# A change to a kernel

A Trainium2 kernel in Tile. Each change is traced through the code before it is run; then its result is given, and at the end why.

## The inputs

From the reference program:

~~~python
D_MODEL = 1024
BATCH = 1
SEQ = 512
DEPTH = 2
MLA_HEADS = 4
MLA_Q_LORA = 384
MLA_KV_LORA = 256
MLA_NOPE_DIM = 128
MLA_ROPE_DIM = 64
MLA_V_DIM = 128
MLA_WIDTH = MLA_HEADS * MLA_V_DIM
ROPE_THETA = 10000.0
Q_BLOCK = 128
MLSTM_HEADS = 4
MLSTM_HEAD_DIM = 64
MLSTM_WIDTH = MLSTM_HEADS * MLSTM_HEAD_DIM
MLSTM_CONV = 5
MLSTM_CHUNK = 64
FNET_GROUPS = 4
FNET_GROUP_DIM = 64
FNET_WIDTH = FNET_GROUPS * FNET_GROUP_DIM
MIX_WIDTH = MLA_WIDTH + MLSTM_WIDTH + FNET_WIDTH
IN_SPLITS = (MLA_Q_LORA, MLA_KV_LORA, MLA_ROPE_DIM, MLSTM_WIDTH, MLSTM_WIDTH, MLSTM_WIDTH, 4 * MLSTM_HEADS, FNET_WIDTH)
D_IN = MLA_Q_LORA + MLA_KV_LORA + MLA_ROPE_DIM + 3 * MLSTM_WIDTH + 4 * MLSTM_HEADS + FNET_WIDTH
D_FF = 2816
PLE_DIM = 256
EPS = 1e-6
kernel_name = 'hybrid_mla_mlstm_fnet_macaron_encoder'
~~~

The reference program's inputs, by name, type and shape:

~~~text
x: float32 [1, 512, 1024]
p: float32 [2, 1, 512, 256]
positions: int32 [1, 512]
ffn1_norm: float32 [2, 1024]
ffn1_w_gate: float32 [2, 1024, 2816]
ffn1_w_up: float32 [2, 1024, 2816]
ffn1_w_down: float32 [2, 2816, 1024]
mix_norm: float32 [2, 1024]
w_in: float32 [2, 1024, 1744]
mla_q_norm: float32 [2, 384]
mla_w_uq: float32 [2, 384, 768]
mla_kv_norm: float32 [2, 256]
mla_w_ukv: float32 [2, 256, 1024]
mlstm_conv_w: float32 [2, 5, 256]
mlstm_conv_b: float32 [2, 256]
mlstm_w_q: float32 [2, 4, 64, 64]
mlstm_w_k: float32 [2, 4, 64, 64]
mlstm_i_bias: float32 [2, 2, 4]
mlstm_f_bias: float32 [2, 2, 4]
mlstm_head_norm: float32 [2, 256]
mlstm_skip: float32 [2, 256]
fnet_w: float32 [2, 4, 64, 64]
fnet_b: float32 [2, 256]
w_out: float32 [2, 1024, 1024]
ffn2_norm: float32 [2, 1024]
ffn2_w_gate: float32 [2, 1024, 2816]
ffn2_w_up: float32 [2, 1024, 2816]
ffn2_w_down: float32 [2, 2816, 1024]
ple_gate_norm: float32 [2, 1024]
ple_w_gate: float32 [2, 1024, 1024]
ple_w_proj: float32 [2, 256, 1024]
ple_post_norm: float32 [2, 1024]
final_norm: float32 [1024]
~~~

## The kernel

This version passes the check below. Parts that the changes do not touch are left out, as marked.

~~~python
import math
from contextlib import ExitStack
import numpy as np
import concourse.bass as bass
import concourse.tile as tile
from concourse import mybir
from concourse._compat import with_exitstack
F32 = mybir.dt.float32
F32R = mybir.dt.float32r
I32 = mybir.dt.int32
AF = mybir.ActivationFunctionType
ALU = mybir.AluOpType
AX = mybir.AxisListType
P = 128
L = 2
D = 1024
T = 512
NT = T // P
NK = D // P
DFF = 2816
NF = DFF // P
QL = 384
KVL = 256
NH = 4
PLE = 256
EPS = 1e-6
HALF = T // 2
LEAD = 5
NB = HALF + 2
CHUNK = 8 * P
MLA_SCALE = (128 + 64) ** -0.5
_G = {}
# ... lines 33 to 37 left out
GW = _off
NG = L * GW + 8
C_ID = 0
C_ID2 = C_ID + P
C_DFT = C_ID2 + 64
C_INV = C_DFT + 2 * P
C_SGN = C_INV + 1
C_N = C_SGN + 1
TWO_PI = 2.0 * math.pi
# ... lines 47 to 49 left out
CH = {}
_n = 0
def _chunks(name, count):
    global _n
    CH[name] = _n
    _n += count
_chunks("f1gu", 2 * NF)
_chunks("f1d", NF)
_chunks("inN", 3)
_chunks("inT", 10)
_chunks("inF", 2)
_chunks("small", 1)
_chunks("ukvv", 1)
_chunks("uqr", 2)
_chunks("ukq", NH)
_chunks("out", 8)
_chunks("f2gu", 2 * NF)
_chunks("f2d", NF)
_chunks("proj", 2)
_chunks("gate", 8)
NCH = _n
@with_exitstack
def trunk(ctx: ExitStack, tc, xT, pT, pos, W, gains, cst, dftc, out):
    nc = tc.nc
    pools = lambda name, bufs, **kw: ctx.enter_context(tc.tile_pool(name=name, bufs=bufs, **kw))
# ... lines 75 to 77 left out
    wp = pools("wp", 3)
    sp = pools("sp", 2)
    ps = pools("ps", 4, space=bass.MemoryType.PSUM)
    def bank(tag="ps"):
        return ps.tile([P, T], F32, tag=tag, name=tag)
    mm = nc.tensor.matmul
    V, S, G = nc.vector, nc.scalar, nc.gpsimd
    gv = cp.tile([P, NG], F32, name="gv")
    nc.gpsimd.dma_start(gv, gains)
    cs = cp.tile([P, C_N], F32, name="cs")
    ident = cs[:, C_ID:C_ID + P]
    ones = cp.tile([P, 1], F32, name="ones")
    V.memset(ones, 1.0)
    onesr = cp.tile([P, 1], F32R, name="onesr")
    S.copy(onesr, ones)
    ident2 = cp.tile([P, 64], F32R, name="ident2")
    def late_constants():
        S.copy(ident2, cs[:, C_ID2:C_ID2 + 64])
    def gcol(l, name, i=0):
        o, _ = _G[name]
        c = l * GW + o + i
        return gv[:, c:c + 1]
    def lo_of(lo, x, hi):
        V.tensor_tensor(lo, x, hi.bitcast(F32), op=ALU.subtract)
    def split(hi, lo, x):
        S.copy(hi, x)
        lo_of(lo, x, hi)
    ahead = {}
    def stream(l, c, width=CHUNK):
        if (l, c) in ahead:
            return ahead.pop((l, c))
        raw = wp.tile([P, width], F32, tag="wraw", name="wraw", bufs=2)
        nc.sync.dma_start(raw, W[l, c, :, 0:width])
        hi = wp.tile([P, width], F32R, tag="whi", name="whi")
        lo = wp.tile([P, width], F32R, tag="wlo", name="wlo")
        split(hi, lo, raw)
        return hi, lo
    def stream_pieces(l, c, n):
        raw = wp.tile([P, CHUNK], F32, tag="wraw", name="wraw", bufs=2)
        hi = wp.tile([P, CHUNK], F32R, tag="whi", name="whi")
        lo = wp.tile([P, CHUNK], F32R, tag="wlo", name="wlo")
        for i in range(n):
            b = slice(i * CHUNK // n, (i + 1) * CHUNK // n)
            nc.sync.dma_start(raw[:, b], W[l, c, :, b])
            split(hi[:, b], lo[:, b], raw[:, b])
            yield hi, lo
    def mm3(o, wh, wl, xh, xl, first, last):
        mm(o, wh, xh, start=first, stop=False)
        mm(o, wh, xl, start=False, stop=False)
        mm(o, wl, xh, start=False, stop=last)
    def rsqrt(y, v, n):
        s = sp.tile([P, n], I32, tag="rs_i", name="rs_i")
        V.tensor_single_scalar(s, v.bitcast(I32), 1, op=ALU.arith_shift_right)
        g = sp.tile([P, n], I32, tag="rs_g", name="rs_g")
        V.tensor_scalar(g, s, -1.0, 1597463007.0, op0=ALU.mult, op1=ALU.add)
        g = g.bitcast(F32)
        for i in range(3):
            a = sp.tile([P, n], F32, tag="rs_a", name="rs_a")
            V.scalar_tensor_tensor(a, g, -0.5, g, op0=ALU.mult, op1=ALU.mult)
            V.tensor_tensor(a, a, v, op=ALU.mult)
            t = y if i == 2 else sp.tile([P, n], F32, tag="rs_y", name="rs_y")
            V.scalar_tensor_tensor(t, a, 1.5, g, op0=ALU.add, op1=ALU.mult)
            g = t
    class Norm:
        def __init__(self, n):
            self.n, self.acc = n, None
        def add(self, x):
            if self.acc is None:
                self.acc = sp.tile([P, T], F32, tag="sqacc", name="sqacc")
                S.activation(self.acc, x, AF.Square)
            else:
                sq = sp.tile([P, T], F32, tag="sq", name="sq", bufs=1)
                S.activation(sq, x, AF.Square)
                V.tensor_tensor(self.acc, self.acc, sq, op=ALU.add)
        def tok(self, by=None):
            pt = bank("pm")
            for c in range(NT):
                mm(pt[:, c:c + 1], self.acc[:, c * P:(c + 1) * P], ones, start=True, stop=True)
            var = sp.tile([P, NT], F32, tag="var", name="var")
            r = sp.tile([P, NT], F32, tag="rtok", name="rtok", bufs=4)
            if by is None:
                V.tensor_scalar(var, pt[:, 0:NT], 1.0 / self.n, EPS, op0=ALU.mult, op1=ALU.add)
            else:
                V.scalar_tensor_tensor(var, pt[:, 0:NT], 1.0 / self.n, by, op0=ALU.mult, op1=ALU.mult)
                V.tensor_tensor(var, var, by, op=ALU.mult)
                V.tensor_scalar(var, var, EPS, None, op0=ALU.add)
            rsqrt(r, var, NT)
            if by is not None:
                V.tensor_tensor(r, r, by, op=ALU.mult)
            return r
        def wide(self, pool):
            def tile(tag, dt=F32):
                return pool.tile([P, T], dt, tag=tag, name=tag, bufs=1)
            hi, lo = tile("nhi", F32R), tile("nlo", F32R)
            split(hi, lo, self.acc)
            pt = bank("pm")
            mm(pt, onesr.to_broadcast([P, P]), hi, start=True, stop=False)
            mm(pt, onesr.to_broadcast([P, P]), lo, start=False, stop=True)
            v, a = tile("nv"), tile("na")
            V.tensor_scalar(v, pt, 1.0 / self.n, EPS, op0=ALU.mult, op1=ALU.add)
            rb = sp.tile([P, T], F32, tag="rbc", name="rbc", bufs=3)
            g = rb.bitcast(I32)
            V.tensor_single_scalar(a.bitcast(I32), v.bitcast(I32), 1, op=ALU.arith_shift_right)
            V.tensor_scalar(g, a.bitcast(I32), -1.0, 1597463007.0, op0=ALU.mult, op1=ALU.add)
            for _ in range(3):
                V.scalar_tensor_tensor(a, rb, -0.5, rb, op0=ALU.mult, op1=ALU.mult)
                V.tensor_tensor(a, a, v, op=ALU.mult)
                V.scalar_tensor_tensor(rb, a, 1.5, rb, op0=ALU.add, op1=ALU.mult)
            return rb
        def bc(self, r, scale=1.0):
            pb = bank("pm")
            for c in range(NT):
                nc.tensor.transpose(pb[:, c * P:(c + 1) * P], r[:, c:c + 1].to_broadcast([P, P]), ident)
            rb = sp.tile([P, T], F32, tag="rbc", name="rbc", bufs=3)
            S.activation(rb, pb, AF.Copy, scale=scale)
            return rb
    cosT = cp.tile([P, T], F32, name="cosT")
    sinT = cp.tile([P, T], F32, name="sinT")
    def rope_tables():
        def tile(tag, dt=F32, bufs=None):
            return sp.tile([P, T], dt, tag=tag, name="rope", bufs=bufs)
        pi = tile("sq", I32, 1)
        nc.scalar.dma_start(pi, pos)
        r = tile("rbc", bufs=3)
        V.tensor_copy(r, pi)
        V.tensor_scalar(r, r, cs[:, C_INV:C_INV + 1], None, op0=ALU.mult)
        k = tile("rbc", bufs=3)
        V.tensor_scalar(k, r, 1.0 / TWO_PI, None, op0=ALU.mult)
        big = 1.5 * 2.0 ** 23
        V.tensor_scalar(k, k, big, None, op0=ALU.add)
        V.tensor_scalar(k, k, -big, None, op0=ALU.add)
        k1 = tile("sqacc")
        big1 = 1.5 * 2.0 ** 34
        V.tensor_scalar(k1, k, big1, None, op0=ALU.add)
        V.tensor_scalar(k1, k1, -big1, None, op0=ALU.add)
        k0 = tile("sqacc")
        V.tensor_tensor(k0, k, k1, op=ALU.subtract)
        for m, cc in ((k1, _c1), (k0, _c1), (k1, _c2), (k0, _c2), (k, _c3)):
            V.scalar_tensor_tensor(r, m, -cc, r, op0=ALU.mult, op1=ALU.add)
        V.tensor_scalar(r, r, math.pi, -math.pi, op0=ALU.min, op1=ALU.max)
        sn = tile("sq", bufs=1)
        S.activation(sn, r, AF.Sin)
        S.activation(r, r, AF.Sin, scale=0.5)
        V.tensor_scalar(sinT, sn, cs[:, C_SGN:C_SGN + 1], None, op0=ALU.mult)
        V.tensor_tensor(r, r, r, op=ALU.mult)
        V.tensor_scalar(cosT, r, -2.0, 1.0, op0=ALU.mult, op1=ALU.add)
    h = hp.tile([P, NK, T], F32, name="h")
    class Stage:
        def __init__(self, g):
            self.g, self.norm = g, Norm(D)
            self.hi, self.lo = [None] * NK, [None] * NK
        def chunk(self, m, norm=True):
            xh = xp.tile([P, T], F32R, tag="xh", name="xh", bufs=NK)
            S.activation(xh, h[:, m], AF.Copy, scale=self.g(m))
            xl = xp.tile([P, T], F32R, tag="xl", name="xl", bufs=NK)
            V.scalar_tensor_tensor(xl, h[:, m], self.g(m), xh.bitcast(F32), op0=ALU.mult, op1=ALU.subtract)
            self.hi[m], self.lo[m] = xh, xl
            if norm:
                self.norm.add(h[:, m])
        def tok(self):
            self.rt = self.norm.tok()
        def bc(self):
            self.rb = self.norm.bc(self.rt)
    def blocks(o, hi, lo, st, base=0):
        for k in range(NK):
            b = slice((base + k) * P, (base + k + 1) * P)
            mm3(o, hi[:, b], lo[:, b], st.hi[k], st.lo[k], k == 0, k == NK - 1)
    def ffn(l, cgu, cd, st, nxt, first=False):
        with tc.tile_pool(name="ap", bufs=2) as ap:
            acts, todo = [], []
            ready = 3 if first else 0
            def gated(pg, pu):
                t = ap.tile([P, T], F32, tag="t", name="t")
                V.tensor_tensor(t, pg, st.rb, op=ALU.mult)
                S.activation(t, t, AF.Silu)
                a = ap.tile([P, T], F32, tag="a", name="a")
                V.tensor_tensor(a, pu, t, op=ALU.mult)
                ah = ap.tile([P, T], F32R, tag="ah", name="ah", bufs=NF)
                al = ap.tile([P, T], F32R, tag="al", name="al", bufs=NF)
                split(ah, al, a)
                acts.append((ah, al))
            for f in range(NF):
                ps2 = []
                for i in range(2):
                    wh, wl = stream(l, cgu + 2 * f + i)
                    ps2.append(bank("pm" if i else "ps"))
                    blocks(ps2[i], wh, wl, st)
                    if 2 * f + i == ready:
                        st.rb = st.norm.wide(ap)
                todo.append(ps2)
                if 2 * f + 1 > ready + 1:
                    for x in todo:
                        gated(*x)
                    todo = []
                if first and f == 3:
                    late_constants()
                    rope_tables()
            cur, at = None, -1
            for m in range(NK):
                py = bank("pm" if m % 2 else "ps")
                for f in range(NF):
                    b = m * NF + f
                    if b // 8 != at:
                        at = b // 8
                        cur = stream(l, cd + at)
                    c = slice((b % 8) * P, (b % 8 + 1) * P)
                    mm3(py, cur[0][:, c], cur[1][:, c], acts[f][0], acts[f][1], f == 0, f == NF - 1)
                y = ap.tile([P, T], F32, tag="t", name="t")
                V.tensor_tensor(y, py, st.rb, op=ALU.mult)
                V.scalar_tensor_tensor(h[:, m], y, 0.5, h[:, m], op0=ALU.mult, op1=ALU.add)
                nxt.chunk(m)
    def mix(l, st, nxt):
        with tc.tile_pool(name="mp", bufs=1) as mp, tc.manual_schedule(engines={mybir.EngineType.PE}):
            SLOTS = {"t2": 5, "tm": 3, "w1": 6, "sx": 4, "cx": 4, "m": 8, "hs": 2, "lat": 10}
            def t2(name, tag="t2", dt=F32):
                return mp.tile([P, T], dt, tag=tag, name=name, bufs=SLOTS[tag])
            def pair(name, tag):
                return t2(name + "h", tag, F32R), t2(name + "l", tag, F32R)
            def xpair():
                return (xp.tile([P, T], F32R, tag="xh", name="xh", bufs=NK),
                        xp.tile([P, T], F32R, tag="xl", name="xl", bufs=NK))
            def inT(i, tag="ps"):
                wh, wl = stream(l, CH["inT"] + i)
                pt = bank(tag)
                blocks(pt, wh, wl, st)
                return pt
            ys = [None] * NK
            def tokens(first, n, width, after=()):
                per = -(-NK // n)
                pns = [bank() for _ in range(NT)]
                for k in range(NK):
                    if k % per == 0:
                        wh, wl = stream(l, first + k // per, width * min(per, NK - k))
                    b = slice((k % per) * width, (k % per + 1) * width)
                    for c in range(NT):
                        ts = slice(c * P, (c + 1) * P)
                        xh, xl, pn = st.hi[k][:, ts], st.lo[k][:, ts], pns[c][:, 0:width]
                        mm(pn, xh, wh[:, b], start=k == 0, stop=False)
                        mm(pn, xh, wl[:, b], start=False, stop=False)
                        mm(pn, xl, wh[:, b], start=False, stop=k == NK - 1)
                    if k in after:
                        after[k]()
                return pns
            va = mp.tile([P, NT, NH, 65], F32, name="va")
            V.memset(va[:, :, :, 64:65], 1.0)
            g16 = mp.tile([P, NT, 16], F32, name="g16")
            o = l * GW + _G["ifb"][0]
            pns = tokens(CH["inN"], 3, 272, {3: st.tok, 6: st.bc})
            pmx = [inT(j, "pm") for j in range(2)]
            for c in range(NT):
                V.scalar_tensor_tensor(g16[:, c], pns[c][:, 256:272], st.rt[:, c:c + 1], gv[:, o:o + 16],
                                       op0=ALU.mult, op1=ALU.add)
                S.activation(va[:, c, :, 0:64], pns[c][:, 0:256].rearrange("p (h d) -> p h d", d=64), AF.Copy,
                             scale=st.rt[:, c:c + 1])
            f8 = g16[:, :, 8:16]
            na = mp.tile([P, NT, 8], F32, name="na")
# ... lines 334 to 336 left out
            gp = mp.tile([P, NT, 2, 2, 32], F32, name="gp")
# ... lines 338 to 342 left out
            def row(name):
                return t2(name, "w1")[0:64]
# ... lines 345 to 360 left out
            mprev = mp.tile([64, NT], F32, name="mprev")
# ... lines 362 to 366 left out
            blm = mp.tile([64, NT], F32, name="blm")
            V.tensor_tensor(blm[0:32], b3[0:32, :, P - 1], m3[0:32, :, P - 1], op=ALU.subtract)
            V.tensor_tensor(blm[32:64], b3[32:64, :, 0], m3[32:64, :, 0], op=ALU.subtract)
            dec = mp.tile([64, NT], F32, name="dec")
            V.tensor_tensor(dec, blm, mprev, op=ALU.add)
            S.activation(dec, dec, AF.Exp)
            rhl = mp.tile([P, T], F32R, name="rhl")
# ... lines 374 to 382 left out
            def latent_in(pt, nm, fs, tag):
                f = t2("lat", tag)
                S.copy(f, pt)
                nm.add(pt)
                fs.append(f)
            def latent_out(fs, rb, gname):
                out = []
                for j, f in enumerate(fs):
                    V.scalar_tensor_tensor(f, f, gcol(l, gname, j), rb, op0=ALU.mult, op1=ALU.mult)
                    out.append(pair("lat", "lat"))
                    split(*out[j], f)
                return out
            def halves_swapped(src):
                rot = t2("rot")
                for q in range(4):
                    S.copy(rot[32 * q:32 * q + 32], src[32 * (q ^ 1):32 * (q ^ 1) + 32])
                return rot
            def rope(src, rot):
                V.tensor_tensor(src, src, cosT, op=ALU.mult)
                V.tensor_tensor(rot, rot, sinT, op=ALU.mult)
                V.tensor_tensor(src, src, rot, op=ALU.add)
# ... lines 404 to 408 left out
            for n, z in ((1, qa), (2, qb)):
# ... lines 410 to 414 left out
                for a in range(n):
                    dst = mp.tile([P, NT, 2, 4], F32, name="col%d%d" % (n, a))
# ... lines 417 to 422 left out
            colN = mp.tile([P, NT, 2, 4], F32, name="colN")
# ... lines 424 to 430 left out
            decN = mp.tile([P, 4, NT], F32, name="decN")
# ... lines 432 to 493 left out
            warm = sp.tile([P, 1], F32, tag="mxs", name="warm", bufs=4)
            S.activation(warm, xc[1][:, 0:1], AF.Exp, scale=0.0)
            def gate_out(j):
                pt = inT(2 + j)
                s = t2("sg", "sx")
                V.tensor_tensor(s, pt, st.rb, op=ALU.mult)
                sg.append(s)
            Cst = [mp.tile([P, NT, 2, 65], F32, name="cst%d" % j) for j in range(2)]
            blk = mp.tile([P, 6, 2, 65], F32, name="blk")
            tis = mp.tile([P, 6, 2, 65], F32, name="tis")
# ... lines 504 to 536 left out
            def similar(hd):
                j, e = hd // 2, hd % 2
                er = slice(64 * e, 64 * e + 64)
                pS = pSs[hd] = bank("pm")
                for c in range(NT):
                    ts = slice(c * P, (c + 1) * P)
                    mm(pS[:, ts], kT[j][er, ts], qT[j][er, ts], start=True, stop=True)
            def decay(hd, d):
                pr = bank("ps")
                mm(pr, ident2[:, 32 * d + hd:32 * d + hd + 1].to_broadcast([P, P]), rhl, start=True, stop=True)
                E = t2("E", "tm")
# ... lines 548 to 556 left out
            def outputs(hd, d):
                j, e = hd // 2, hd % 2
                if d == 0:
                    hNs[hd] = mp.tile([P, 2, NT, 65], F32, tag="hN", name="hN", bufs=2)
# ... lines 561 to 572 left out
                den = sp.tile([P, 2, NT], F32, tag="den", name="den")
# ... lines 574 to 583 left out
            def spectral_weights():
                dh, dl = [], []
                for i in range(2):
                    raw = wp.tile([P, NT * NB], F32, tag="wraw", name="wraw", bufs=2)
                    nc.sync.dma_start(raw, dftc[i])
                    a = wp.tile([P, NT * NB], F32R, tag="whi", name="whi")
                    b = wp.tile([P, NT * NB], F32R, tag="wlo", name="wlo")
# ... lines 591 to 603 left out
            def over_time(j, i):
                pu = bank()
                for c in range(NT):
                    b = slice(c * NB, (c + 1) * NB)
                    zb = slice((c % 2) * 256 + j * P, (c % 2) * 256 + (j + 1) * P)
                    zh, zl = zs[c // 2]
                    mm3(pu[:, 0:NB], zh[:, zb], zl[:, zb], dh[i][:, b], dl[i][:, b], c == 0, c == NT - 1)
                uh, ul = pair("u", "t2" if i + j == 2 else "cx")
                split(uh[:, 0:NB], ul[:, 0:NB], pu[:, 0:NB])
                us[j, i] = uh, ul
            def over_features(j, i):
                mb = slice((2 * j + i) * P, (2 * j + i + 1) * P)
                uh, ul = us[j, i]
                pe = E2[j, i] = bank()
                mm3(pe[:, 0:NB], mhl[0][:, mb], mhl[1][:, mb], uh[:, 0:NB], ul[:, 0:NB], True, True)
            def mirrored(j):
                even, odd = E2[j, 0], E2[j, 1]
                os = t2("os")
                S.copy(os[:, 0:NB], odd[:, 0:NB])
                y = t2("yf")
                fb = gcol(l, "fb", j)
                V.scalar_tensor_tensor(y[:, 0:HALF + 1], even[:, 0:HALF + 1], fb, os[:, 0:HALF + 1],
                                       op0=ALU.add, op1=ALU.subtract)
                V.scalar_tensor_tensor(y[:, T - 1:HALF:-1], even[:, 1:HALF], fb, os[:, 1:HALF],
                                       op0=ALU.add, op1=ALU.add)
                ys[6 + j] = pair("y", "cx")
                split(*ys[6 + j], y)
            def head_norm():
                ssq = sp.tile([P, 4 * NT], F32, tag="ssq", name="ssq")
# ... lines 633 to 638 left out
                rr = sp.tile([P, 4 * NT], F32, tag="rr", name="rr")
# ... lines 640 to 644 left out
            def gated_out(j):
                pt = bank("pm")
                for c in range(NT):
                    nc.tensor.transpose(pt[:, c * P:(c + 1) * P], hs[j][:, c * P:(c + 1) * P], ident)
                y = t2("ym", "tm")
                V.scalar_tensor_tensor(y, pt, gcol(l, "hn", j), xc[j], op0=ALU.mult, op1=ALU.add)
                V.tensor_tensor(y, y, sg[j], op=ALU.mult)
                ys[4 + j] = pair("y", "sx")
                split(*ys[4 + j], y)
            def up(wh, wl, base, src):
                pt = bank()
                for j in range(len(src)):
                    b = slice((base + j) * P, (base + j + 1) * P)
                    mm3(pt, wh[:, b], wl[:, b], src[j][0], src[j][1], j == 0, j == len(src) - 1)
                return pt
            kqs, qr, vs, probs, turned, pys = [], [], [], {}, {}, {}
            def ups(hd):
                wh, wl = stream(l, CH["ukq"] + hd, 640)
                k, q = xpair(), xpair()
                split(*k, up(wh, wl, 0, ck))
                split(*q, up(wh, wl, 2, cq))
                kqs.append((k, q))
            def rotary(i):
                wh, wl = stream(l, CH["uqr"] + i, 384)
                pt = up(wh, wl, 0, cq)
                f = t2("f")
                S.copy(f, pt)
                return f, halves_swapped(pt)
            def rotated(f, rot):
                rope(f, rot)
                for e in range(2):
                    q = t2("qr", "w1", F32R)
                    src = f[64 * e:64 * e + 64]
                    S.copy(q[0:64], src)
                    lo_of(q[64:128], src, q[0:64])
                    qr.append(q)
            def value(c):
                pt = bank()
                ts = slice(c * P, (c + 1) * P)
                for j in range(2):
                    b = slice(j * T, (j + 1) * T)
                    mm3(pt, ck[j][0][:, ts], ck[j][1][:, ts], vw[0][:, b], vw[1][:, b], j == 0, j == 1)
                v = xpair()
                split(*v, pt)
                vs.append(v)
            def score(hd, c):
# ... lines 691 to 696 left out
                mx = sp.tile([P, 1], F32, tag="mxs", name="mxs", bufs=4)
                V.tensor_reduce(mx, pS, axis=AX.X, op=ALU.max, negate=True)
                pr = t2("prob", "m")
                sm = sp.tile([P, 1], F32, tag="sms", name="sms", bufs=4)
# ... lines 701 to 707 left out
            def turn(hd, kt):
                pt = bank()
                for c in range(NT):
                    nc.tensor.transpose(pt[:, c * P:(c + 1) * P], probs[hd, c][:, kt * P:(kt + 1) * P], ident)
                turned[hd, kt] = pair("p", "t2")
                split(*turned[hd, kt], pt)
            def apply(hd, kt):
                if kt == 0:
                    pys[hd] = bank()
                b = slice(hd * P, (hd + 1) * P)
                mm3(pys[hd], vs[kt][0][:, b], vs[kt][1][:, b], *turned[hd, kt], kt == 0, kt == NT - 1)
                if kt == NT - 1:
                    ys[hd] = pair("y", ("hs", "tm", "lat", "lat")[hd])
                    split(*ys[hd], pys[hd])
            def output(m, ks, po=None):
                if po is None:
                    po = bank("pm" if m % 2 else "ps")
                    wos[m] = stream(l, CH["out"] + m)
                wh, wl = wos[m]
                for k in ks:
                    b = slice(k * P, (k + 1) * P)
                    mm3(po, wh[:, b], wl[:, b], ys[k][0], ys[k][1], k == 6, k == 3)
                if k == 3:
                    V.tensor_tensor(h[:, m], h[:, m], po, op=ALU.add)
                    nxt.chunk(m)
                return po
# ... lines 734 to 812 left out
    def ple(l, st, nxt):
        with tc.tile_pool(name="pp", bufs=2) as pp:
            raw = wp.tile([P, 2 * T], F32, tag="wraw", name="wraw", bufs=2)
            nc.sync.dma_start(raw, pT[l])
            ph = wp.tile([P, 2 * T], F32R, tag="whi", name="whi")
            pl = wp.tile([P, 2 * T], F32R, tag="wlo", name="wlo")
# ... lines 819 to 822 left out
            for m in range(NK):
# ... lines 824 to 833 left out
                e = pp.tile([P, T], F32, tag="e", name="e", bufs=NK)
# ... lines 835 to 837 left out
            def gate(i, pg, ts):
                t = pp.tile([P, T], F32, tag="t", name="t")[:, ts]
                V.tensor_tensor(t, pg, st.rb[:, ts], op=ALU.mult)
                S.activation(t, t, AF.Sigmoid)
                V.tensor_tensor(t, t, es[i][:, ts], op=ALU.mult)
                V.tensor_tensor(h[:, i, ts], h[:, i, ts], t, op=ALU.add)
            def post(r):
                rb = nm.bc(r)
                for i in range(NK):
                    V.scalar_tensor_tensor(es[i], es[i], gcol(l, "post", i), rb, op0=ALU.mult, op1=ALU.mult)
# ... lines 848 to 861 left out
            def fg(m):
                return gv[:, L * GW + m:L * GW + m + 1]
# ... lines 864 to 866 left out
            def final_tok(b):
                pt = bank("pm")
                for c in range(NT // 2):
                    cs2 = slice(c * P, (c + 1) * P)
                    mm(pt[:, c:c + 1], accs[b][:, cs2], ones, start=True, stop=False)
                    for i, sq in enumerate(sqs[b]):
                        mm(pt[:, c:c + 1], sq[:, cs2], ones, start=False, stop=i == 1)
                var = sp.tile([P, NT], F32, tag="var", name="var")[:, 0:NT // 2]
                V.tensor_scalar(var, pt[:, 0:NT // 2], 1.0 / D, EPS, op0=ALU.mult, op1=ALU.add)
                r = sp.tile([P, NT], F32, tag="rtok", name="rtok", bufs=4)
                rsqrt(r[:, 0:NT // 2], var, NT // 2)
                rs.append(r)
            def final_out(b):
                pb = bank("pm")
                for c in range(NT // 2):
                    nc.tensor.transpose(pb[:, c * P:(c + 1) * P], rs[b][:, c:c + 1].to_broadcast([P, P]), ident)
                pb = pb[:, 0:T // 2]
                for i, (m, n) in enumerate(((0, 4), (4, 7), (7, 8))):
                    x = h[:, m:n, half[b]]
                    if n < NK:
                        V.tensor_tensor(x, x, pb.unsqueeze(1).to_broadcast([P, n - m, T // 2]), op=ALU.mult)
                    else:
                        V.scalar_tensor_tensor(x[:, 0], x[:, 0], fg(m), pb, op0=ALU.mult, op1=ALU.mult)
                    (nc.scalar if i % 2 else nc.sync).dma_start(out[:, m:n, half[b]], x)
            for b in range(2):
                pgs = []
                acc = pp.tile([P, T // 2], F32, tag="acc", name="acc")
                accs.append(acc)
                for m in range(NK):
                    if b == 0:
                        raw = pp.tile([P, CHUNK], F32, tag="gr", name="gr", bufs=3)
                        nc.sync.dma_start(raw, W[l, CH["gate"] + m])
                        gw.append((pp.tile([P, CHUNK], F32R, tag="gh", name="gh", bufs=NK),
                                   pp.tile([P, CHUNK], F32R, tag="gl", name="gl", bufs=NK)))
# ... lines 901 to 914 left out
                    for i in ((), (), (0, 1, 2), (m,))[min(m, 3)]:
                        gate(i, pgs[i], half[b])
                        sq = acc if i == 0 else pp.tile([P, T // 2], F32, tag="sq", name="sq")
# ... lines 918 to 926 left out
    def stage(l, name):
        return Stage(lambda m: gcol(l, name, m))
    st = stage(0, "ffn1")
    c = CH["f1gu"]
    pieces = stream_pieces(0, c, 4)
    for m in range(NK):
        nc.scalar.dma_start(h[:, m], xT[:, m])
        st.chunk(m, norm=False)
        if m < 4:
            ahead[0, c] = next(pieces)
        if m in (3, 5):
            ahead[0, c + m // 2] = stream(0, c + m // 2)
    nc.scalar.dma_start(cs, cst)
    for m in range(NK):
        st.norm.add(h[:, m])
    for l in range(L):
        s_mix, s_f2, s_pl = stage(l, "mix"), stage(l, "ffn2"), stage(l, "pleg")
        ffn(l, CH["f1gu"], CH["f1d"], st, s_mix, l == 0)
        mix(l, s_mix, s_f2)
        ffn(l, CH["f2gu"], CH["f2d"], s_f2, s_pl)
        st = stage(l + 1, "ffn1") if l + 1 < L else None
        ple(l, s_pl, st and st.chunk)
def _lhs(w):
    k, m = w.shape
    return w.reshape(k // P, P, m // P, P).transpose(2, 1, 0, 3).reshape(m // P, P, k)
def _rhs(w):
    k, n = w.shape
    return w.reshape(k // P, P, n).transpose(1, 0, 2).reshape(P, -1)
def _cols(v):
    return v.reshape(-1, P).T
def _pack(a):
    W = np.zeros((L, NCH, P, CHUNK), np.float32)
    gains = np.zeros((P, NG), np.float32)
    for l in range(L):
        def put(name, i, blk):
            W[l, CH[name] + i, :, :blk.shape[1]] = blk
        for n in ("1", "2"):
            g, u = _lhs(a[f"ffn{n}_w_gate"][l]), _lhs(a[f"ffn{n}_w_up"][l])
            for f in range(NF):
                put(f"f{n}gu", 2 * f, g[f])
                put(f"f{n}gu", 2 * f + 1, u[f])
            d = _lhs(a[f"ffn{n}_w_down"][l]).reshape(NK, P, NF, P).transpose(1, 0, 2, 3).reshape(P, NF, CHUNK)
            for f in range(NF):
                put(f"f{n}d", f, d[:, f])
        w = a["w_in"][l]
        o = np.cumsum([0, QL, KVL, 64, 256, 256, 256, 16, 256])
        cq, ckv, kr, mx, mv, mo, mif, fin = (w[:, o[i]:o[i + 1]] for i in range(8))
        r = _rhs(np.concatenate([mv, mif], 1))
        put("inN", 0, r[:, 0:816])
        put("inN", 1, r[:, 816:1632])
        put("inN", 2, r[:, 1632:])
        tiles = _lhs(np.concatenate([mx, mo, ckv, kr, kr, cq], 1))
        for i in range(10):
            put("inT", i, tiles[i])
        r = _rhs(fin)
        put("inF", 0, r[:, :CHUNK])
        put("inF", 1, r[:, CHUNK:])
        w = a["mla_w_uq"][l].reshape(QL, NH, 192)
        w = np.concatenate([w[:, :, 128:].reshape(QL, 256), w[:, :, :128].reshape(QL, 512)], 1)
        t = _lhs(w)
        put("uqr", 0, t[0])
        put("uqr", 1, t[1])
        w = a["mla_w_ukv"][l].reshape(KVL, NH, 256)
        tk = _lhs(w[:, :, :128].reshape(KVL, 512))
        for hd in range(NH):
            put("ukq", hd, np.concatenate([tk[hd], t[2 + hd]], 1))
        put("ukvv", 0, _rhs(w[:, :, 128:].reshape(KVL, 512)))
        for i, n in enumerate(("mlstm_w_q", "mlstm_w_k", "fnet_w")):
            for hd in range(NH):
                e = 64 * (hd % 2)
                c = (2 * i + hd // 2) * P + e
                W[l, CH["small"], e:e + 64, c:c + 64] = a[n][l][hd]
        t = _lhs(a["w_out"][l])
        for m in range(NK):
            put("out", m, t[m])
        t = _lhs(a["ple_w_proj"][l])
        for i in range(2):
            put("proj", i, np.concatenate(list(t[4 * i:4 * i + 4]), 1))
        t = _lhs(a["ple_w_gate"][l])
        for m in range(NK):
            put("gate", m, t[m])
        for n, v in (("ffn1", a["ffn1_norm"][l]), ("mix", a["mix_norm"][l]), ("ffn2", a["ffn2_norm"][l]),
                     ("pleg", a["ple_gate_norm"][l]), ("post", a["ple_post_norm"][l]), ("qn", a["mla_q_norm"][l]),
# ... lines 1010 to 1019 left out
def _constants():
    cst = np.zeros((P, C_N), np.float64)
    cst[:, C_ID:C_ID + P] = np.eye(P)
    cst[:, C_ID2:C_ID2 + 64] = np.tile(np.eye(64), (2, 1))
# ... lines 1024 to 1036 left out
def kernel(**inputs):
# ... lines 1038 to 1041 left out
    W, gains = _pack(a)
# ... lines 1043 to 1051 left out
    args = [nc.dram_tensor(f"in_{n}", v.shape, mybir.dt.from_np(v.dtype), kind="ExternalInput").ap()
            for n, v in arrays.items()]
    args.append(nc.dram_tensor("out_0", (P, NK, T), F32, kind="ExternalOutput").ap())
# ... lines 1055 to 1060 left out
~~~

## The check

Each version is built for the chip and then run in the instruction-level simulator with its race detector on. The run must end, and the outputs must be finite and agree with the reference within bounds. A version can fail by a data race, a semaphore race, a deadlock, NaN or inf, wrong values, a read of memory that it has not written, or a refusal by the build. The simulator fills memory that was never written with NaN and refuses most reads of bytes that still belong to an earlier tile. Tile gives a tile its slot at its first write; tiles of one tag take their slots in the order in which the code first writes them, while other ready work may be reordered; a deadlock over slots is found when the kernel is built.

## Change 1, to the kernel above

~~~diff
--- before.py
+++ after.py
@@ -26,6 +26,11 @@
 EPS = 1e-6
 HALF = T // 2
 LEAD = 5
+H = T // 2
+PLAIN = 4
+GROUPS = (5, 5, 4, 4, 4)
+NA = max(GROUPS) + 1
+QD = 6
 NB = HALF + 2
 CHUNK = 8 * P
 MLA_SCALE = (128 + 64) ** -0.5
@@ -165,15 +170,13 @@
             if by is not None:
                 V.tensor_tensor(r, r, by, op=ALU.mult)
             return r
-        def wide(self, pool):
-            def tile(tag, dt=F32):
-                return pool.tile([P, T], dt, tag=tag, name=tag, bufs=1)
+        def wide(self, tile):
             hi, lo = tile("nhi", F32R), tile("nlo", F32R)
             split(hi, lo, self.acc)
             pt = bank("pm")
             mm(pt, onesr.to_broadcast([P, P]), hi, start=True, stop=False)
             mm(pt, onesr.to_broadcast([P, P]), lo, start=False, stop=True)
-            v, a = tile("nv"), tile("na")
+            v, a = tile("nv", F32), tile("na", F32)
             V.tensor_scalar(v, pt, 1.0 / self.n, EPS, op0=ALU.mult, op1=ALU.add)
             rb = sp.tile([P, T], F32, tag="rbc", name="rbc", bufs=3)
             g = rb.bitcast(I32)
@@ -243,49 +246,267 @@
             b = slice((base + k) * P, (base + k + 1) * P)
             mm3(o, hi[:, b], lo[:, b], st.hi[k], st.lo[k], k == 0, k == NK - 1)
     def ffn(l, cgu, cd, st, nxt, first=False):
-        with tc.tile_pool(name="ap", bufs=2) as ap:
-            acts, todo = [], []
+        with tc.tile_pool(name="ap", bufs=1) as ap, tc.manual_schedule():
+            items, clock = [], [0.0]
+            def item(us, run, tasks=()):
+                items.append((clock[0], run, tasks))
+                clock[0] += us
+            def tile(tag, bufs, shape, dt=F32):
+                return ap.tile([P] + shape, dt, tag=tag, name=tag, bufs=bufs)
+            def qd(name="qd", dt=F32):
+                return tile("qd", QD, [T], dt)
+            def qa():
+                return tile("qa", 4, [T])
+            def pw():
+                return tile("pw", 6, [2, T], F32R)
+            acts = {}
+            def act(f):
+                if f not in acts:
+                    acts[f] = tile("ah", NA, [T], F32R), tile("al", NA, [T], F32R)
+                return acts[f]
+            def chunk_tasks(w, c, halves=False):
+                if (l, c) in ahead:
+                    w["hl"] = ahead.pop((l, c))
+                    return []
+                def dma():
+                    w["raw"] = wp.tile([P, CHUNK], F32, tag="wraw", name="wraw", bufs=2)
+                    nc.sync.dma_start(w["raw"], W[l, c])
+                def prep():
+                    hi = wp.tile([P, CHUNK], F32R, tag="whi", name="whi")
+                    lo = wp.tile([P, CHUNK], F32R, tag="wlo", name="wlo")
+                    for i in range(1 + halves):
+                        b = slice(i * CHUNK // (1 + halves), (i + 1) * CHUNK // (1 + halves))
+                        S.copy(hi[:, b], w["raw"][:, b])
+                    lo_of(lo, w["raw"], hi)
+                    w["hl"] = hi, lo
+                return [(12.0, dma), (7.0, prep)]
+            todo = []
             ready = 3 if first else 0
-            def gated(pg, pu):
-                t = ap.tile([P, T], F32, tag="t", name="t")
+            Th, Tl = [], []
+            def gated(f, pg, pu):
+                t = qa()
                 V.tensor_tensor(t, pg, st.rb, op=ALU.mult)
                 S.activation(t, t, AF.Silu)
-                a = ap.tile([P, T], F32, tag="a", name="a")
-                V.tensor_tensor(a, pu, t, op=ALU.mult)
-                ah = ap.tile([P, T], F32R, tag="ah", name="ah", bufs=NF)
-                al = ap.tile([P, T], F32R, tag="al", name="al", bufs=NF)
-                split(ah, al, a)
-                acts.append((ah, al))
-            for f in range(NF):
-                ps2 = []
+                V.tensor_tensor(t, pu, t, op=ALU.mult)
+                split(*act(f), t)
+            def combined(i):
+                xg = tile("pw", 6, [2, T])
+                for j in range(2):
+                    S.activation(xg[:, j], h[:, i + 4 * j], AF.Copy, scale=st.g(i + 4 * j))
+                t = tile("pw", 6, [4, H])
+                (b11, b12), (b21, b22) = ((xg[:, j, 0:H], xg[:, j, H:T]) for j in range(2))
+                G.tensor_tensor(t[:, 0], b11, b12, op=ALU.subtract)
+                G.tensor_tensor(t[:, 1], b22, b12, op=ALU.subtract)
+                V.scalar_tensor_tensor(t[:, 2], t[:, 0], -1.0, b22, op0=ALU.mult, op1=ALU.subtract)
+                V.scalar_tensor_tensor(t[:, 3], t[:, 2], -1.0, b21, op0=ALU.mult, op1=ALU.subtract)
+                hi, lo = tile("th", 4, [4, H], F32R), tile("tl", 4, [4, H], F32R)
+                split(hi, lo, t)
+                Th.append(hi)
+                Tl.append(lo)
+            def plain(f, i, w):
+                def run():
+                    if i == 0:
+                        todo.append((f, bank("ps"), bank("pm")))
+                    blocks(todo[-1][1 + i], *w["hl"], st)
+                    n = 2 * f + i
+                    if n == ready:
+                        st.rb = st.norm.wide(qd)
+                    if n > ready + 1 and i:
+                        for x in todo:
+                            gated(*x)
+                        todo.clear()
+                    if n > 2 * PLAIN - 5:
+                        combined(n - 2 * PLAIN + 4)
+                return run
+            for f in range(PLAIN):
                 for i in range(2):
-                    wh, wl = stream(l, cgu + 2 * f + i)
-                    ps2.append(bank("pm" if i else "ps"))
-                    blocks(ps2[i], wh, wl, st)
-                    if 2 * f + i == ready:
-                        st.rb = st.norm.wide(ap)
-                todo.append(ps2)
-                if 2 * f + 1 > ready + 1:
-                    for x in todo:
-                        gated(*x)
-                    todo = []
-                if first and f == 3:
-                    late_constants()
-                    rope_tables()
-            cur, at = None, -1
-            for m in range(NK):
-                py = bank("pm" if m % 2 else "ps")
-                for f in range(NF):
-                    b = m * NF + f
-                    if b // 8 != at:
-                        at = b // 8
-                        cur = stream(l, cd + at)
-                    c = slice((b % 8) * P, (b % 8 + 1) * P)
-                    mm3(py, cur[0][:, c], cur[1][:, c], acts[f][0], acts[f][1], f == 0, f == NF - 1)
-                y = ap.tile([P, T], F32, tag="t", name="t")
-                V.tensor_tensor(y, py, st.rb, op=ALU.mult)
+                    w = {}
+                    tasks = chunk_tasks(w, cgu + 2 * f + i)
+                    item(5.6, plain(f, i, w), tasks)
+            U = {}
+            def parts(u, src):
+                p = U[u]["w", src] = pw()
+                S.copy(p[:, 0], U[u][src])
+                lo_of(p[:, 1], U[u][src], p[:, 0])
+            def load(u, name, half, add=None):
+                up = W[l, cgu + 2 * u + 1]
+                gate = W[l, cgu + 2 * u]
+                def dma():
+                    U[u][name] = qd()
+                    nc.sync.dma_start(U[u][name], up[:, half * T:(half + 1) * T])
+                def acc():
+                    nc.gpsimd.dma_start(U[u][name], up[:, T:2 * T] if add == "A22" else gate[:, 0:T],
+                                        accum_op=ALU.add)
+                return [(24.0, dma), (17.0, acc)] if add else [(17.0, dma)]
+            def sums(u):
+                d = U[u]
+                raw = d["gate"]["raw"]
+                d["S2"] = qa()
+                V.tensor_tensor(d["S2"], raw[:, 0:T], d["S1"], op=ALU.add)
+                d["S4"] = qa()
+                V.tensor_tensor(d["S4"], raw[:, T:2 * T], d["S2"], op=ALU.add)
+            def right(name):
+                if name in ("B11", "B21", "B22"):
+                    k0, c = {"B11": (0, 0), "B21": (4, 0), "B22": (4, H)}[name]
+                    return [(st.hi[k0 + i][:, c:c + H], st.lo[k0 + i][:, c:c + H]) for i in range(4)]
+                j = ("T1", "T3", "T2", "T4").index(name)
+                return [(Th[i][:, j], Tl[i][:, j]) for i in range(4)]
+            def product(u, o, wh, wl, name, first):
+                for i, (bh, bl) in enumerate(right(name)):
+                    b = slice(i * P, (i + 1) * P)
+                    for j, (x, y) in enumerate(((wh, bh), (wh, bl), (wl, bh))):
+                        mm(U[u][o], x[:, b], y, start=first and i + j == 0, stop=i == 3 and j == 2,
+                           skip_group_check=not first)
+            def small(tag):
+                return tile(tag, 2, [H])
+            h1, h2 = slice(0, H), slice(H, T)
+            def finish(u):
+                d = U[u]
+                S.activation(d["g2"], d["g2"], AF.Silu)
+                G.tensor_tensor(d["g2"], d["g2"], d["c22"], op=ALU.mult)
+            def finish2(u):
+                d = U.pop(u)
+                ah, al = act(u)
+                split(ah[:, h2], al[:, h2], d["g2"])
+            def p1(u, after=None):
+                U[u] = {"gate": {}}
+                def run():
+                    d = U[u]
+                    d["B"] = bank("ps")[:, 0:H]
+                    hi, lo = d["gate"]["hl"]
+                    product(u, "B", hi[:, 0:T], lo[:, 0:T], "B11", True)
+                    d["g1"] = small("g1")
+                    S.copy(d["g1"], d["B"])
+                    if after is not None:
+                        finish(after)
+                return run, chunk_tasks(U[u]["gate"], cgu + 2 * u, True)
+            def p5(u, after=None):
+                def run():
+                    d = U[u]
+                    d["E"] = bank("ps")[:, 0:H]
+                    p = d["w", "S1"]
+                    product(u, "E", p[:, 0], p[:, 1], "T1", True)
+                    if after is not None:
+                        finish2(after)
+                def prep():
+                    parts(u, "S1")
+                    sums(u)
+                return run, load(u, "S1", 0, "A22") + [(7.0, prep)]
+            def p2(u):
+                def run():
+                    d = U[u]
+                    d["A"] = bank("pm")[:, 0:H]
+                    hi, lo = d["gate"]["hl"]
+                    product(u, "A", hi[:, T:2 * T], lo[:, T:2 * T], "B21", True)
+                    V.tensor_tensor(d["g1"], d["g1"], d["A"], op=ALU.add)
+                    G.tensor_tensor(d["g1"], d["g1"], st.rb[:, h1], op=ALU.mult)
+                return run, []
+            def p6(u):
+                def run():
+                    d = U[u]
+                    p = d["w", "S2"]
+                    product(u, "B", p[:, 0], p[:, 1], "T2", False)
+                    d["g2"] = small("g2")
+                    S.copy(d["g2"], d["B"])
+                return run, [(7.0, lambda: parts(u, "S2"))]
+            def p7(u):
+                def run():
+                    d = U[u]
+                    p = d["w", "S3"]
+                    product(u, "B", p[:, 0], p[:, 1], "T3", False)
+                    d["c22"] = small("c22")
+                    S.copy(d["c22"], d["B"])
+                    V.scalar_tensor_tensor(d["c22"], d["E"], -1.0, d["c22"], op0=ALU.mult, op1=ALU.subtract)
+                return run, load(u, "S3", 0, "A11") + [(7.0, lambda: parts(u, "S3"))]
+            def p4(u):
+                def run():
+                    d = U[u]
+                    p = d["w", "A22"]
+                    product(u, "B", p[:, 0], p[:, 1], "T4", False)
+                    V.scalar_tensor_tensor(d["g1"], d["B"], -1.0, d["g1"], op0=ALU.mult, op1=ALU.mult)
+                    ah, al = act(u)
+                    split(ah[:, h1], al[:, h1], d["g1"])
+                return run, load(u, "A22", 1) + [(7.0, lambda: parts(u, "A22"))]
+            def p3(u, nxt_u):
+                def run():
+                    d = U[u]
+                    p = d["w", "S4"]
+                    product(u, "E", p[:, 0], p[:, 1], "B22", False)
+                    V.tensor_tensor(d["g2"], d["g2"], d["E"], op=ALU.add)
+                    G.tensor_tensor(d["g2"], d["g2"], st.rb[:, h2], op=ALU.mult)
+                    if nxt_u is not None:
+                        S.activation(U[nxt_u]["g1"], U[nxt_u]["g1"], AF.Silu)
+                return run, [(7.0, lambda: parts(u, "S4"))]
+            pys = {}
+            def flush(m, last):
+                y = qa()
+                V.tensor_tensor(y, pys.pop(m), st.rb, op=ALU.mult)
                 V.scalar_tensor_tensor(h[:, m], y, 0.5, h[:, m], op0=ALU.mult, op1=ALU.add)
-                nxt.chunk(m)
+                if last:
+                    nxt.chunk(m)
+            def down(f0, nf, pieces, last):
+                ws = {}
+                for m, a, b in pieces:
+                    tasks, new = [], []
+                    for j in range((m * nf + a) // 8, (m * nf + b - 1) // 8 + 1):
+                        if j not in ws:
+                            ws[j] = {}
+                            tasks += chunk_tasks(ws[j], cd + f0 + j)
+                    def run(m=m, a=a, b=b):
+                        if a == 0:
+                            pys[m] = bank("pm" if m % 2 or last and m < 4 else "ps")
+                        for i in range(a, b):
+                            hi, lo = ws[(m * nf + i) // 8]["hl"]
+                            c = slice((m * nf + i) % 8 * P, ((m * nf + i) % 8 + 1) * P)
+                            mm3(pys[m], hi[:, c], lo[:, c], *acts[f0 + i], i == 0, i == nf - 1)
+                        if b == nf:
+                            flush(m, last)
+                    yield 0.7 * (b - a), run, tasks
+            def put(us, rt):
+                item(us, *rt)
+            SL = 1.434
+            put(SL, p1(PLAIN))
+            put(SL, p5(PLAIN))
+            put(SL, p2(PLAIN))
+            item(0.0, lambda: S.activation(U[PLAIN]["g1"], U[PLAIN]["g1"], AF.Silu))
+            g, f0 = 0, 0
+            for u in range(PLAIN, NF - 1):
+                prev = u - 1 if u > PLAIN else None
+                put(SL, p6(u))
+                put(SL, p1(u + 1, prev))
+                put(SL, p7(u))
+                put(SL, p5(u + 1, prev))
+                put(SL, p4(u))
+                put(SL, p2(u + 1))
+                put(SL, p3(u, u + 1))
+                if u == f0 + GROUPS[g]:
+                    for x in down(f0, GROUPS[g], [(m, 0, GROUPS[g]) for m in range(NK)], False):
+                        item(*x)
+                    if first and g == 0:
+                        item(0.0, late_constants)
+                        item(0.0, rope_tables)
+                    f0 += GROUPS[g]
+                    g += 1
+            u, n = NF - 1, GROUPS[g]
+            order = [(m, 0, n - 1) for m in range(4)] + [(m, n - 1, n) for m in range(4)]
+            ds = list(down(f0, n, order + [(m, 0, n) for m in range(4, NK)], True))
+            put(SL, p6(u))
+            item(*ds[0])
+            item(0.0, lambda: finish(u - 1))
+            put(SL, p7(u))
+            item(*ds[1])
+            item(0.0, lambda: finish2(u - 1))
+            put(SL, p4(u))
+            put(SL, p3(u, None))
+            item(0.0, lambda: (finish(u), finish2(u)))
+            for x in ds[2:]:
+                item(*x)
+            tasks = sorted(((t0 - lead, i, fn) for i, (t0, _, ts) in enumerate(items) for lead, fn in ts),
+                           key=lambda x: x[:2])
+            for t0, run, _ in items:
+                while tasks and tasks[0][0] <= t0:
+                    tasks.pop(0)[2]()
+                run()
     def mix(l, st, nxt):
         with tc.tile_pool(name="mp", bufs=1) as mp, tc.manual_schedule(engines={mybir.EngineType.PE}):
             SLOTS = {"t2": 5, "tm": 3, "w1": 6, "sx": 4, "cx": 4, "m": 8, "hs": 2, "lat": 10}
@@ -965,9 +1186,13 @@
             for f in range(NF):
                 put(f"f{n}gu", 2 * f, g[f])
                 put(f"f{n}gu", 2 * f + 1, u[f])
-            d = _lhs(a[f"ffn{n}_w_down"][l]).reshape(NK, P, NF, P).transpose(1, 0, 2, 3).reshape(P, NF, CHUNK)
-            for f in range(NF):
-                put(f"f{n}d", f, d[:, f])
+            d = _lhs(a[f"ffn{n}_w_down"][l]).reshape(NK, P, NF, P).transpose(1, 0, 2, 3)
+            f0 = 0
+            for nf in GROUPS:
+                blk = d[:, :, f0:f0 + nf].reshape(P, nf, CHUNK)
+                for i in range(nf):
+                    put(f"f{n}d", f0 + i, blk[:, i])
+                f0 += nf
         w = a["w_in"][l]
         o = np.cumsum([0, QL, KVL, 64, 256, 256, 256, 16, 256])
         cq, ckv, kr, mx, mv, mo, mif, fin = (w[:, o[i]:o[i + 1]] for i in range(8))
~~~

### Trace

1. The diff, in order.
- Constants: H=256, PLAIN=4, GROUPS (5,5,4,4,4), NA=6, QD=6.
- `wide(self, tile)`: its four scratch tiles come from tag "qd".
- `ffn`: pool "ap" gets tags qd 6, qa 4, pw 6, ah/al 6 each, th/tl 4 each, g1/g2/c22 2 each. A manual schedule of items and lead-timed tasks is added. Units 0..3 are plain; units 4..21 use a seven-product scheme over PSUM tiles B, E, A. The down projection runs per group.
- `_pack`: f1d/f2d are packed group by group.

2. Packing. `d[:, :, f0:f0 + nf]` is (P, 8, nf, 128), reshaped to (P, nf, 1024), so block (m, i) sits at flat block m*nf+i. `down` reads chunk (m*nf+i)//8, column block (m*nf+i)%8, from `cd + f0 + j`. For group 1, m=7, i=4: flat 39, chunk 4, block 7. The sum 5+5+4+4+4=22 equals NF. The two layouts match.

3. Do the signs give the right values? Let A11/A12 be the gate halves, A21/A22 the up halves. The code forms S1=A21+A22, S2=A11+S1, S4=A12+S2, S3=A21+A11, and t0=B11-B12, t1=B22-B12, t2=-t0-B22, t3=-t2-B21. This is the Winograd form with up negated. B=P1+S2·t2+S3·t1+A22·t3 gives -up on half 1, and `V.scalar_tensor_tensor(d["g1"], d["B"], -1.0, ...)` restores the sign. c22 = -E - B is read in p7 while E holds only P5, giving +up on half 2. g2 = (P1+P6)+(P5+P3) is gate on half 2. `right` maps T1,T3,T2,T4 to 0..3, which agrees. The algebra holds.

4. PSUM accumulation after mid-group reads: `start=first and i + j == 0` is true only for P1, P5 and A's first matmul. B and E keep their own banks, so no other clear reaches their bits; the Trainium skill's PSUM page allows a synchronised read of a partial sum. Banks "ps": B(u), E(u), B(u+1), E(u+1) make 4 of 4; during a group's `down` only B(u+1), E(u+1) stay, leaving two. Banks "pm" in the last group: m=0..3, four of four. In the first FFN's plain part, three pu banks plus the bank of `wide` make four. All fit.

5. Operand legality. `G.tensor_tensor` touches xg, t, g1, g2, c22 and st.rb, all SBUF. The `accum_op=ALU.add` DMA is issued from gpsimd, which the DMA page of the Trainium skill requires for accumulation, and it has equal fp32 dtypes. Both DMAs write the same tile, so Tile orders them.

6. Space. ap: pw 24576, qd 12288, qa 8192, ah+al 24576, th+tl 32768, small 6144: 108544 bytes. The rest, from printed shapes: h 16384, xh/xl 32768, wp 8×4128=33024, sqacc/sq/rbc 12288, cos/sin 4096, cs 1800, ident2 256, and small tiles plus gv near 2 KiB: about 102.9 KB. The sum is about 211.4 KB against about 212,800 bytes. It appears to fit; gv's width is in left-out lines, so the last bytes cannot be formed.

7. Can slots block?
- qd: S1 and S3 live 17 us, A22 10 us, in a 10 us period. At t=39.2 live are S1(4), S3(4), S1(5), A22(4), S3(5): five. At 44.8 the prep of S1(4) (39.23) frees one before S1(6) (39.47) takes one.
- pw: about five at most.
- qa: S4(u), S4(u+1), S2(u+1) and y, four of four.
- g1 and g2: two each.
- whi, nf=5 down: at m=1 chunks 0, 1, 2; at m=2 chunks 1, 2, 3; at m=4 chunks 2, 3, 4. Three of three.
- wraw: two.

No cycle was found in these counts.

8. Who writes each act tile, and when? For units 4..21, half 1 comes from p4(f), `split(ah[:, h1], al[:, h1], d["g1"])`. For units 4..21, half 2 comes only from finish2(f), `split(ah[:, h2], al[:, h2], d["g2"])`. In iteration u, p5(u+1, prev) runs finish2(u-1). First group: `down` starts after iteration 5, whose prev is 4, so acts 0..4 are whole and act 5 is half written: six live of NA=6. Middle group f0=10: after iteration 14, act 13 is whole. These close.

9. The last group: does its first piece read only whole tiles? `range(PLAIN, NF - 1)` ends with u=20, where prev=19, so finish2(19) is the last one run in the loop. p4(20) has written act 20 half 1 only. Then u=21, n=4, f0=18, and `order` begins with (0, 0, 3). The items run p6(21), `item(*ds[0])`, finish(20), p7(21), `item(*ds[1])`, finish2(20).

ds[0] loops i=0,1,2 and calls `mm3(pys[m], ..., *acts[f0 + i], ...)`, that is acts 18, 19, 20, each over the full [P, T]. Columns 256..511 of act 20's ah and al have no writer yet; finish2(20) is two pieces later, so ds[1] reads the same bytes.

10. Does a task supply them earlier? Tasks hold only DMAs, chunk preps, `parts` and `sums`; none calls finish2. finish(20), which gates g2, itself follows ds[0]. The dependency tracker can order the later write after the read, but cannot move it ahead. Act 20 is the 21st tile of a six-slot tag, so its unwritten half still carries bytes of a tile of an earlier unit. The suspicion stands for every schedule.

11. Remaining places. ds[2] onward run after finish2(20) and finish2(21), so acts 18..21 are whole there. rope_tables takes two rbc slots beside st.rb, three of three. The "qd" scratch of `wide` is done before S1(4) is loaded.

12. Weighing: values, banks, slots and operands close, and space is tight but appears to fit. The certain fault is the matmul of ds[0] reading act 20's second half before `finish2(u - 1)`. The forecast is a refused read of bytes that still belong to an earlier tile, in the tail of the first FFN. Wrong values would be only what such a read yields if let through.

Verdict before the run: it reads memory that it has not written, or goes out of bounds (chance of passing: 4 in 100).

### Result

The version read memory that it had not written, or went out of bounds.

~~~text
RuntimeError: Attempt to read data for sbuf tensor ah_3658 (id: 505) accessed memory that's potentially conflicting with
  - ah_2496 (line 255, id: 355)
~~~

## Trying a fix

Step 9 found it: `ds[0]` reads act 20 before `finish2(20)` writes its second half. The message agrees: ah_3658 (id 505) is the tile read, and those bytes still belong to ah_2496 (line 255, id 355), an earlier tile of tag "ah".

~~~diff
--- before.py
+++ after.py
@@ -491,10 +491,10 @@
             order = [(m, 0, n - 1) for m in range(4)] + [(m, n - 1, n) for m in range(4)]
             ds = list(down(f0, n, order + [(m, 0, n) for m in range(4, NK)], True))
+            item(0.0, lambda: finish(u - 1))
             put(SL, p6(u))
+            item(0.0, lambda: finish2(u - 1))
             item(*ds[0])
-            item(0.0, lambda: finish(u - 1))
             put(SL, p7(u))
             item(*ds[1])
-            item(0.0, lambda: finish2(u - 1))
             put(SL, p4(u))
             put(SL, p3(u, None))
~~~

Acts 18, 19 and 20 are whole before `ds[0]`; act 21 is still completed before the pieces that read it. Only items of 0.0 us move, so no start time or task position changes, and no tile or bank is added. `finish(20)` needs only g2 and c22 from p3(20) and p7(20). The remaining risk is a fault later in the run, such as a race or values outside the bounds, that the refused read hid. Chance of passing: 82 in 100.

The patched version passed the check.

The pass confirms the order: `finish2(u - 1)` now stands before `item(*ds[0])`, so act 20 is whole at its first read; the patched version was not run on a chip. This cures the fault and keeps every piece of `order`. It gives up the overlap of `ds[0]` and `p7(21)` with the gating of act 20's second half, on which `ds[0]` now waits. The loop's `down` calls need no mending.

## Why change 1 failed

The order, `ds[0]` reading act 20 before `finish2(20)` writes its second half, comes from the code; the refusal comes from the message. Before the change, `gated` split each act whole into a tag with `bufs=NF`, and the down loop began after the last of them. Now an act is written in two halves into a tag of six slots, so an unwritten half keeps an earlier act's bytes. A chip would multiply the leftover values into output blocks m=0 and m=1 and give wrong sums (not run).

The trace in hindsight. The trace's forecast was right. Step 9 decided it, by running `range(PLAIN, NF - 1)` to its end and setting `order` against the place of finish2(20); step 10 ruled out a task as writer. Step 7 has one false number: "S1(6) (39.47)". The task is due at 44.8 + 13·1.434 − 24 = 39.44 and is issued before the item at 44.8; the order after 39.23 stands. Step 6 rested on gv's left-out width. Step 12's "in the tail of the first FFN" follows from the code, since every `ffn` call has the same tail and the first call reaches it first; the message names no FFN. The patched version differs only in the order of items in that tail, so its pass settles the doubts on space, slots, banks and the sign algebra as far as build and simulator go.

To carry over. When a pipelined rewrite writes a tile in halves at different items, list the writer of each half and compare it with the first full-width reader, especially in the hand-written tail after the loop.
